# A change to a kernel

A Trainium2 kernel in Tile. Each change is traced through the code before it is run; then its result is given, and at the end why.

## The inputs

From the reference program:

~~~python
D_MODEL = 1024
BATCH = 1
SEQ = 512
DEPTH = 1
CHUNK = 64
Q_BLOCK = 128
MEM_LEN = 256
MIX_WIDTH = D_MODEL
FOX_WIDTH = MIX_WIDTH // 2
FOX_HEAD_DIM = 64
FOX_HEADS = FOX_WIDTH // FOX_HEAD_DIM
GLA_WIDTH = MIX_WIDTH - FOX_WIDTH
GLA_HEADS = 4
GLA_VALUE_DIM = GLA_WIDTH // GLA_HEADS
GLA_KEY_DIM = GLA_VALUE_DIM // 2
GLA_KEY_WIDTH = GLA_HEADS * GLA_KEY_DIM
GLA_GATE_RANK = 16
GLA_TAU = 16.0
XATTN_HEADS = 4
XATTN_HEAD_DIM = D_MODEL // XATTN_HEADS
D_FF = 4 * D_MODEL
EPS = 1e-6
IN_SIZES = (FOX_WIDTH, FOX_WIDTH, FOX_WIDTH, FOX_HEADS,
            GLA_KEY_WIDTH, GLA_KEY_WIDTH, GLA_WIDTH, GLA_GATE_RANK, GLA_WIDTH)
IN_WIDTH = sum(IN_SIZES)
DEPTH_2 = 2
N_A_LAYERS = DEPTH_2 // 2
N_B_LAYERS = DEPTH_2 - N_A_LAYERS
CONV_WIDTH = 31
HEAD_DIM = 64
N_HEADS = D_MODEL // HEAD_DIM
N_KV_HEADS = N_HEADS // 4
GROUP = N_HEADS // N_KV_HEADS
WINDOW = 128
BLOCK = 128
N_BUCKETS = 32
MAX_DISTANCE = 128
D_FF_2 = -(-8 * D_MODEL // (3 * 256)) * 256
NEG_INF = -1e30
def setup_inputs(seed=0):
    out = dict(first_inputs(seed))
    for name, value in second_inputs(seed + 1).items():
        if name != "x":
            out[name + "_2"] = value
    return out
def setup_inputs(seed=0):
    import zlib
    import numpy as np
    out = dict(_drawn_inputs(seed))
    spreads = {}
    factors = {'fox_b_f': 2.769,
     'fox_q_norm_g': 8.0,
     'fox_k_norm_g': 8.0,
     'gla_b_gate': 8.0,
     'gla_out_norm_g': 6.251,
     'norm_xattn_g': 8.0,
     'norm_mem_g': 8.0,
     'xattn_q_norm_g': 8.0,
     'xattn_k_norm_g': 8.0,
     'norm_mlp_g': 3.053,
     'conv_b_pw1_2': 49.09,
     'conv_b_dw_2': 27.128,
     'conv_ln_b_2': 53.76,
     'conv_b_pw2_2': 33.712,
     'norm_kv_2': 28.008,
     'sinks_2': 32.184,
     'norm_ffn_2': 8.0,
     'conv_ln_g_2': 8.0,
     'rel_bias_2': 3.026}
    for name, (base, spread) in spreads.items():
        noise = np.random.default_rng([zlib.crc32(name.encode()), seed]).standard_normal(out[name].shape)
        drawn = base * np.exp(spread * noise) if base else spread * noise
        out[name] = __import__('jax').numpy.asarray(drawn.astype(out[name].dtype))
    for name, factor in factors.items():
        out[name] = (out[name] * factor).astype(out[name].dtype)
    return out
~~~

## The kernel

This version passes the check below. Parts that the changes do not touch are left out, as marked.

~~~python
import math
from contextlib import ExitStack
import numpy as np
import concourse.bass as bass
import concourse.tile as tile
from concourse import bass_utils, mybir
from concourse._compat import with_exitstack
F32 = mybir.dt.float32
F32R = mybir.dt.float32r
BF16 = mybir.dt.bfloat16
I32 = mybir.dt.int32
U8 = mybir.dt.uint8
AF = mybir.ActivationFunctionType
ALU = mybir.AluOpType
AX = mybir.AxisListType
PSUM = bass.MemoryType.PSUM
DRAM = bass.MemoryType.DRAM
P = 128
D = 1024
S = 512
NT = D // P
NB = S // P
M = 256
DFF2 = 2816
NF2 = DFF2 // P
EPS = 1e-6
NEG = -1e30
TAPS = 31
PAD = TAPS - 1
FQ, FK, FV, FF, GQ, GK, GV, GLR, GR = 0, 512, 1024, 1536, 1544, 1800, 2056, 2568, 2584
COLS = {}
_n = 0
for _name, _w in [
    ("g_mix", 8), ("g_xat", 8), ("g_mem", 8), ("g_mlp", 8), ("g_mix0", 8), ("g_mix1", 8),
    ("g_ffn0", 8), ("g_ffn1", 8), ("g_kv", 8), ("g_fin", 8), ("b_pw1", 16), ("b_dw", 8),
    ("ln_g", 8), ("ln_b", 8), ("b_pw2", 8), ("b_gate", 2), ("g_gla", 4), ("g_fq", 1),
    ("g_fk", 1), ("g_xq", 2), ("g_xk", 2), ("b_f", 1), ("sinks", 16), ("w_dw", 8 * TAPS),
    ("rel", 16), ("w_g2", 256),
]:
    COLS[_name] = (_n, _w)
    _n += _w
NCOL = _n
PAIRS = [(t, 4 + t) for t in range(4)] + [(8 + t, 12 + t) for t in range(4)]
HPERM = [h for pair in PAIRS for h in pair]
FBLK = [8, 7, 7]
CUT = [(3, 19)] * 7 + [(10, 24)]
def t5_bucket_onehot():
    max_exact = 16
    d = np.arange(128)
    ratio = np.log(np.maximum(d, 1).astype(np.float32) / np.float32(max_exact)) / np.float32(
        math.log(128 / max_exact))
    large = max_exact + (ratio.astype(np.float32) * np.float32(16)).astype(np.int32)
    b = np.where(d < max_exact, d, np.minimum(large, 31))
    oh = np.zeros((P, 384), np.float32)
    for dd in range(128):
        oh[b[dd], 255 - dd] = 1.0
    neg = np.full((P, 384), NEG, np.float32)
    neg[:, 128:256] = 0.0
    return oh, neg
def shape_constants():
    ident = np.eye(P, dtype=np.float32)
    ones = np.ones((P, P), np.float32)
    q = np.arange(P)
    causal = np.where(q[None, :] <= q[:, None], 0.0, NEG).astype(np.float32)
    glam = ((q[:, None] // 64 == q[None, :] // 64) & (q[:, None] <= q[None, :])).astype(np.float32)
    reset = np.ones((P, S), np.float32)
    reset[:, ::64] = 0.0
    sel = np.zeros((P, 8), np.float32)
    for h in range(8):
# ... lines 70 to 72 left out
        sel[96 + h, h] = 1.0
    oh, neg = t5_bucket_onehot()
    return np.concatenate([ident, ones, causal, glam, reset, sel, oh, neg], axis=1)
KC = {"ident": (0, 128), "ones": (128, 128), "causal": (256, 128), "glam": (384, 128),
      "reset": (512, 512), "sel": (1024, 8), "oh": (1032, 384), "neg": (1416, 384)}
PHASES = ["mix", "xattn", "mlp", "conv", "ffn0", "band", "ffn1"]
def weight_plan(phases):
    r = lambda a, n: list(range(a, a + n))
    fm = lambda w, cols, r0=0, nk=8: ("fm", w, r0, nk, cols)
    tm = lambda w, c0: [("tm", w, 0, 4, r(c0, 512)), ("tm", w, 512, 4, r(c0, 512))]
    plan = []
    for ph in phases:
        if ph == "mix":
            first = r(FF, 8) + [-1] * 24 + r(GLR, 16) + [-1] * 80
            cols = first + r(GK, 256) + r(GQ, 256) + r(GR, 512) + [-1] * 128
            plan += [fm("w_in", cols[i * 256:(i + 1) * 256]) for i in range(5)]
            for c in (GV, FK, FV, FQ):
                plan += tm("w_in", c)
            for c in (0, 512, 1024, 1536) if "xattn" in phases else ():
                plan += tm("xattn_wkv", c)
            plan += [fm("w_out", r(i * 256, 256)) for i in range(4)]
        elif ph == "xattn":
            plan += [fm("xattn_wq", r(i * 256, 256)) for i in range(4)]
            plan += [fm("xattn_wo", r(i * 256, 256)) for i in range(4)]
        elif ph == "mlp":
            for fb in range(4):
                plan += [fm("mlp_w1", r(fb * 1024 + i * 256, 256)) for i in range(4)]
                plan += [fm("mlp_w2", r(i * 256, 256), fb * 1024) for i in range(4)]
        elif ph == "conv":
            plan += [fm("conv_w_pw1_2", r(i * 128, 128) + r(D + i * 128, 128)) for i in range(8)]
            plan += [fm("conv_w_pw2_2", r(i * 256, 256)) for i in range(4)]
        elif ph in ("ffn0", "ffn1"):
            l = int(ph[-1])
# ... lines 106 to 117 left out
def pack_weights(inp, plan):
    out = np.zeros((len(plan), P, 2048), np.float32)
    cache = {}
    def get(w):
        if w not in cache:
            if isinstance(w, tuple):
                cache[w] = np.asarray(inp[w[0]])[w[1]]
            else:
                a = np.asarray(inp[w])
                cache[w] = a[0] if a.ndim == 3 else a
        return cache[w]
    qr = [h * 64 + i for h in HPERM for i in range(64)]
    for u, (kind, w, r0, nk, cols) in enumerate(plan):
# ... lines 131 to 137 left out
def pack_cols(inp):
    c = np.zeros((P, NCOL), np.float32)
    def put(name, a):
        o, w = COLS[name]
        assert a.shape[1] == w, (name, a.shape)
        c[:a.shape[0], o:o + w] = a
    fmv = lambda v: np.asarray(v).reshape(-1, P).T
    A = lambda n: np.asarray(inp[n])
# ... lines 146 to 174 left out
def drive(main, filler):
    due = 0.0
    for want in main:
        due += want
        while due > 0:
            step = next(filler, None)
            if step is None:
                due = 0.0
                break
            due -= step
    return filler
def drain(filler):
    for _ in filler:
        pass
class Builder:
    def __init__(self, ctx, tc, phases, xT, memT, wst, cst, kst, out):
# ... lines 191 to 193 left out
        pool = lambda name, bufs=1, **k: ctx.enter_context(tc.tile_pool(name=name, bufs=bufs, **k))
# ... lines 195 to 202 left out
        self.u_loaded = 0
        self.u_split = 0
        self.u_used = 0
        self.raw, self.spl = {}, {}
        self.n = 0
    def nm(self, s):
        self.n += 1
        return f"{s}_{self.n}"
    def tmp(self, shape=None, dt=F32, name="t"):
        return self.tp.tile(shape or [P, S], dt, tag="t2k", name=self.nm(name))
    def small(self, shape, dt=F32, name="s"):
        return self.sp.tile(shape, dt, tag="small", name=self.nm(name), bufs=24)
    def bank(self, name="ps"):
        return self.pp.tile([P, S], F32, tag="ps", name=self.nm(name))
    def act_quad(self, name, halves=(0, 1)):
        a = {}
        for h in halves:
            for part in "HL":
                t = self.ap_.tile([P, 4, S], F32R, tag="a8", name=self.nm(name + part))
                a["q" + part, h] = t
                for k in range(4):
                    a[part, 4 * h + k] = t[:, k, :]
        return a
    @staticmethod
    def kt(a, part, k):
        return a[part, k]
    def col(self, name, i=0, n=1):
        o, w = COLS[name]
        return self.cst[:, o + i:o + i + n]
    def usize(self, u):
        kind, w, r0, nk, cols = self.plan[u]
        return nk, len(cols)
    def load(self, parts=None, i=0):
        u = self.u_loaded
        if u >= len(self.plan):
            return
        nk, c = self.usize(u)
        n = nk * c
        t = self.wp.tile([P, 2048], F32, tag="raw", name=self.nm("raw"))
        self.nc.sync.dma_start(out=t[:, :n], in_=self.wst[u, :, :n])
        self.raw[u] = t
        self.u_loaded += 1
    def open_unit(self):
        u = self.u_split
        nk, c = self.usize(u)
        H = self.wp.tile([P, 2048], F32R, tag="wH", name=self.nm("wH"))
        L = self.wp.tile([P, 2048], F32R, tag="wL", name=self.nm("wL"))
        view = lambda t: t[:, :nk * c].rearrange("p (k c) -> p k c", c=c)
        self.spl[u] = (view(H), view(L), nk)
        self.u_split += 1
        return H, L
    def split_cols(self, raw, H, L, s):
        self.nc.scalar.copy(H[:, s], raw[:, s])
        self.nc.vector.tensor_tensor(L[:, s], raw[:, s], H[:, s].bitcast(F32), ALU.subtract)
    def split(self):
        u = self.u_split
        if u >= len(self.plan):
            return
        while self.u_loaded <= u:
            self.load()
        nk, c = self.usize(u)
        raw = self.raw.pop(u)
        H, L = self.open_unit()
        self.split_cols(raw, H, L, slice(0, nk * c))
    def unit(self):
        u = self.u_used
        while self.u_split <= u:
            self.split()
        self.u_used += 1
        while self.u_loaded <= u + 2 and self.u_loaded < len(self.plan):
            self.load()
        if self.u_split <= u + 1:
            self.split()
        return self.spl.pop(u)
    def mm3(self, out, aH, aL, bH, bL, start, stop):
        mm = self.nc.tensor.matmul
        mm(out, lhsT=aH, rhs=bH, start=start, stop=False)
        mm(out, lhsT=aH, rhs=bL, start=False, stop=False)
        mm(out, lhsT=aL, rhs=bH, start=False, stop=stop)
    def fm_steps(self, ps, W, ct, x, ks, first, last, n=S):
        H, L, nk = W
        cs = slice(ct * P, (ct + 1) * P)
        for k in ks:
            self.mm3(ps[:, :n], H[:, k, cs], L[:, k, cs], self.kt(x, "H", k)[:, :n],
                     self.kt(x, "L", k)[:, :n], k == first, k == last)
            yield 0.65
    def fm_gen(self, W, ct, x, done):
        nk = W[2]
        ps = self.bank("mm")
        yield from self.fm_steps(ps, W, ct, x, range(nk), 0, nk - 1)
        done(ps)
    def fm(self, W, ct, x):
        out = []
        drain(self.fm_gen(W, ct, x, out.append))
        return out[0]
    def tm_gen(self, x, nb, evac):
        banks = [self.bank("mm") for _ in range(nb)]
        for half in range(2):
            H, L, nk = self.unit()
            for b in range(nb):
                ts = slice(b * P, (b + 1) * P)
                for k in range(4):
                    kk = half * 4 + k
# ... lines 306 to 310 left out
    def kouter(self, x, prepare):
        W = []
        ps = [self.bank("mm") for _ in range(4)]
        for k in range(4):
            prepare(k)
            if not W:
                W = [self.unit(), self.unit()] if self.u_used else self.first_units(2)
            for c in range(4):
                drain(self.fm_steps(ps[c], W[c // 2], c % 2, x, [k], 0, 7))
        for k in range(4, 8):
            prepare(k)
        return ps, lambda c: drain(self.fm_steps(ps[c], W[c // 2], c % 2, x, range(4, 8), 0, 7))
    def newton(self, v, n, out=None):
        nc = self.nc
        y = out if out is not None else self.small([P, n])
        i = self.small([P, n], I32)
        t = self.small([P, n])
        nc.vector.tensor_scalar(i, v.bitcast(I32), 1, None, ALU.arith_shift_right)
        nc.vector.tensor_scalar(y.bitcast(I32), i, -1, 0x5F3759DF, ALU.mult, ALU.add)
        for _ in range(3):
            nc.vector.tensor_tensor(t, y, y, ALU.mult)
            nc.vector.scalar_tensor_tensor(t, t, -0.5, v, ALU.mult, ALU.mult)
            nc.vector.scalar_tensor_tensor(y, t, 1.5, y, ALU.add, ALU.mult)
        return y
    def ssq_add(self, tiles_seen, src, n=S, eng=None):
        nc = self.nc
        if tiles_seen == 0:
            self.ssq = self.sp.tile([P, S], F32, tag="ssq", name=self.nm("ssq"), bufs=2)
            nc.scalar.activation(self.ssq[:, :n], src, AF.Square)
        else:
            q = self.tmp(name="sq")
            nc.scalar.activation(q[:, :n], src, AF.Square)
            (eng or nc.gpsimd).tensor_tensor(self.ssq[:, :n], self.ssq[:, :n], q[:, :n], ALU.add)
    def token_sums(self, src, n=S):
        nb = n // P
        ps = self.bank()
        for j in range(nb):
            self.nc.tensor.matmul(ps[:, j:j + 1], lhsT=src[:, j * P:(j + 1) * P], rhs=self.ones[:, 0:1],
                                  start=True, stop=True)
        return ps[:, :nb]
    def rms_col(self, n=S):
        nc = self.nc
        nb = n // P
        s = self.token_sums(self.ssq, n)
        v = self.small([P, nb])
        nc.vector.tensor_scalar(v, s, 1.0 / D, EPS, ALU.mult, ALU.add)
        r = self.sp.tile([P, nb], F32, tag="rcol", name=self.nm("rcol"), bufs=3)
        self.newton(v, nb, r)
        return r
    def bcast_ps(self, r, nb):
        nc = self.nc
        dg = self.tmp([P, nb, P], name="dg")
        ps = self.bank()
        for j in range(nb):
            nc.vector.tensor_scalar(dg[:, j, :], self.ident, r[:, j:j + 1], None, ALU.mult)
        nc.tensor.matmul(ps[:, :nb * P], lhsT=self.ones, rhs=dg.rearrange("p a b -> p (a b)"), start=True, stop=True)
        return ps
    def bcast(self, r, nb):
        ps = self.bcast_ps(r, nb)
        rb = self.sp.tile([P, S], F32, tag="rbc", name=self.nm("rbc"), bufs=2)
        self.nc.scalar.copy(rb[:, :nb * P], ps[:, :nb * P])
        return rb
    def split_gain(self, x, k, src, gcol, n=S):
        H, L = self.kt(x, "H", k)[:, :n], self.kt(x, "L", k)[:, :n]
        self.nc.scalar.activation(H, src, AF.Copy, scale=gcol)
        self.nc.vector.scalar_tensor_tensor(L, src, gcol, H.bitcast(F32), ALU.mult, ALU.subtract)
    def split_ap(self, H, L, src):
        self.nc.scalar.copy(H, src)
        self.nc.vector.tensor_tensor(L, src, H.bitcast(F32), ALU.subtract)
    def split_plain(self, x, k, src):
        self.split_ap(x["H", k], x["L", k], src)
    def add_h(self, t, ps, bias=None):
        nc = self.nc
        if bias is None:
            nc.vector.tensor_tensor(self.h[:, t, :], ps, self.h[:, t, :], ALU.add)
        else:
            nc.vector.scalar_tensor_tensor(self.h[:, t, :], ps, bias, self.h[:, t, :], ALU.add, ALU.add)
    def finish_h(self, t):
        if t == 0 and self.gnext:
            self.x = self.act_quad("x")
        if self.gnext:
            self.split_gain(self.x, t, self.h[:, t, :], self.col(self.gnext, t))
            self.ssq_add(t, self.h[:, t, :])
        elif self.phases[-1] == "ffn1":
            self.ssq_add(t, self.h[:, t, :], eng=self.nc.vector)
            self.nc.scalar.activation(self.h[:, t, :], self.h[:, t, :], AF.Copy, scale=self.col("g_fin", t))
    def first_units(self, n):
        us = []
        for u in range(n):
            us.append(self.spl.pop(u))
            self.u_used += 1
        return us
    def build(self):
# ... lines 404 to 406 left out
        self.cst = self.cp.tile([P, NCOL], F32, name="cst")
        self.kst = self.cp.tile([P, 512], F32, name="kst")
        self.h = self.hp.tile([P, NT, S], F32, name="h")
        self.ident = self.kst[:, 0:128]
        self.ones = self.kst[:, 128:256]
# ... lines 412 to 416 left out
        for u in range(2):
            raws.append(self.wp.tile([P, 2048], F32, tag="raw", name=self.nm("raw")))
# ... lines 419 to 431 left out
        def prepare(k):
            if k in self.prepared:
                return
            self.prepared.add(k)
            self.finish_h(k)
            if k % 2 == 0:
                for u in range(2):
                    nk, c = self.usize(u)
                    if k < nk:
                        self.split_cols(raws[u], *hl[u], slice(k * c, min(k + 2, nk) * c))
# ... lines 442 to 453 left out
    def final(self):
        nc = self.nc
        if self.phases[-1] == "ffn1":
            r = self.rms_col()
            rb = self.bcast_ps(r, 4)
            for k in range(NT):
                o = self.tmp(name="o")
                nc.vector.tensor_tensor(o, self.h[:, k, :], rb, ALU.mult)
                (nc.sync, nc.scalar)[k % 2].dma_start(out=self.out[:, k, :], in_=o)
        else:
            nc.sync.dma_start(out=self.out, in_=self.h)
    def project(self, y, bias=None, early=None):
        tiles = {}
        units = []
        def finish(t):
            self.add_h(t, tiles[t], None if bias is None else self.col(bias, t))
            self.finish_h(t)
        def pre(ks, n):
            for t in range(n):
                if t % 2 == 0:
                    units.append(self.unit())
                tiles[t] = self.bank("mm")
                yield from self.fm_steps(tiles[t], units[t // 2], t % 2, y, ks, ks[0], None)
        def rest(done_ks):
            ks = [k for k in range(8) if k not in done_ks]
            n = len(tiles)
            for t in range(8):
                if t >= n:
                    if t % 2 == 0:
                        units.append(self.unit())
                    tiles[t] = self.fm(units[t // 2], t % 2, y)
                else:
                    drain(self.fm_steps(tiles[t], units[t // 2], t % 2, y, ks, None, ks[-1]))
                finish(t)
        return pre, rest
    def tm_rows(self, ps, r):
        o = self.tmp(name="row")
        self.nc.scalar.activation(o, ps, AF.Copy, scale=r)
        return o
# ... lines 493 to 508 left out
    def transposes(self, x):
        ps = self.bank().rearrange("p (a b) -> p a b", b=P)
        for t in range(4):
            self.nc.tensor.transpose(ps[:, t, :], x[:, t * P:(t + 1) * P], self.ident)
        return ps
    def logsig(self, ps, bias, n, rows=P):
        nc = self.nc
        a, g = self.tmp(name="lsa")[:rows, :n], self.tmp(name="lsg")[:rows, :n]
        nc.scalar.activation(a, ps, AF.Abs, bias=bias)
        nc.scalar.activation(a, a, AF.Exp, scale=-1.0)
        nc.scalar.activation(a, a, AF.Ln, bias=1.0)
        nc.vector.tensor_scalar(g, ps, bias, 0.0, ALU.add, ALU.min)
        nc.vector.tensor_tensor(g, g, a, ALU.subtract)
        return g
    def ph_mix(self, ph):
        nc, tc = self.nc, self.tc
        p1 = self.scope.enter_context(tc.tile_pool(name="p1", bufs=1))
        gfn, self.gnext = self.gnext, self.gfirst
        E = {}
        sel = p1.tile([P, 8], F32R, name="sel")
# ... lines 529 to 531 left out
        idb, cab = p1.tile([P, P], BF16, name="idb"), p1.tile([P, P], BF16, name="cab")
        nc.vector.tensor_copy(idb, self.ident)
        nc.vector.tensor_copy(cab, self.causal)
        gm = p1.tile([P, P], U8, name="gm")
        nc.vector.tensor_copy(gm, self.glam)
        fv = p1.tile([P, 4, S], F32, name="fv")
        chl = p1.tile([P, S], F32R, name="chl")
        nc.gpsimd.memset(chl.bitcast(F32), 0.0)
        qk, rows = {}, {"fk": [], "fq": []}
        def turn(nm):
            o = self.ap_.tile([P, 4, S], F32, tag="a8", name=self.nm(nm))
            qk[nm] = o
            if nm == "fq":
                gs = self.small([P, 1])
                nc.vector.tensor_scalar(gs, self.col("g_fq"), 0.125, None, ALU.mult)
            else:
                gs = self.col("g_fk")
            for b in range(4):
                ps = self.transposes(rows[nm][b])
                nc.scalar.activation(o[:, :, b * P:(b + 1) * P], ps, AF.Copy, scale=gs)
        with tc.tile_pool(name="pg", bufs=1) as pool:
# ... lines 553 to 557 left out
            def dense():
                yield from put("fk")
                self.head_norm(rows["fk"], 8, 64)
                yield from tm(lambda b, ps: nc.scalar.activation(fv[:, b, :], ps, AF.Copy, scale=r[:, b:b + 1]))
# ... lines 562 to 567 left out
        self.px = self.scope.enter_context(tc.tile_pool(name="px", bufs=1))
        pre, rest = self.project(y)
        def dense2():
            if "xattn" in self.phases:
                yield from self.memory_kv()
            yield from pre(range(4, 8), 3)
# ... lines 574 to 585 left out
        def scores(i):
            h, b = items[i]
            t, j = h // 2, h % 2
            n = (b + 1) * P
            rs, cs = slice(j * 64, j * 64 + 64), slice(j * 64, j * 64 + 40)
            ps = self.bank("fs")
            nc.tensor.matmul(ps[:, :n], lhsT=qk["fq"][rs, t, b * P:n], rhs=qk["fk"][rs, t, :n], start=True, stop=False)
            nc.tensor.matmul(ps[:, :n], lhsT=sel[cs, h:h + 1].to_broadcast([40, P]), rhs=chl[cs, :n],
                             start=False, stop=False)
            nc.tensor.matmul(ps[:, b * P:n], lhsT=idb, rhs=cab, start=False, stop=True)
            probs[i] = self.softmax(ps[:, :n], n)
        def turn(i):
            h, b = items[i]
            n = (b + 1) * P
            ps = self.bank("ft")
            p = probs.pop(i)
            for kb in range(b + 1):
                nc.tensor.transpose(ps[:, kb * P:(kb + 1) * P], p[:, kb * P:(kb + 1) * P], self.ident)
            pt = self.tmp(name="pt")
            (nc.vector.tensor_copy if b == 3 else nc.scalar.copy)(pt[:, :n], ps[:, :n])
            pts[i] = pt
        def values(i):
            h, b = items[i]
            t, j = h // 2, h % 2
            rs = slice(j * 64, j * 64 + 64)
            if t not in po:
                po[t] = self.bank("fo")
            pt = pts.pop(i)
            for kb in range(b + 1):
                nc.tensor.matmul(po[t][rs, b * P:(b + 1) * P], lhsT=fv[:, kb, h * 64:(h + 1) * 64],
                                 rhs=pt[:, kb * P:(kb + 1) * P], start=kb == 0, stop=kb == b)
            if j == 1 and b == 0:
                self.split_plain(y, t, po[t])
# ... lines 619 to 627 left out
    def gla_front(self, pool, chl, E):
        nc = self.nc
        T = lambda shape, name, dt=F32: pool.tile(shape, dt, name=name)
# ... lines 631 to 635 left out
        rb = self.bcast(r, 4)
        more(1)
        W = {}
        def tile_fm(i):
            if i < 4:
                if i >= 2:
                    more(i)
                return ps4[i]
            if i % 2 == 0:
                W[0] = self.unit()
            return self.fm(W[0], i % 2, x)
# ... lines 647 to 649 left out
        def ev_k(t):
            ps = ps4[1 + t]
            gk = self.tmp(name="gk")
            nc.vector.tensor_tensor(gk, ps, rb, ALU.mult)
            gks.append(gk)
# ... lines 655 to 668 left out
        for t in range(2):
# ... lines 670 to 673 left out
            bc.append(pool.tile([P, S], F32, name=f"bc{t}"))
            nc.vector.tensor_tensor_scan(bc[t], reset, g, 0.0, ALU.mult, ALU.add)
        kd, qd = T([P, 2, S], "kd"), T([P, 2, S], "qd")
# ... lines 677 to 708 left out
        gv = self.ap_.tile([P, 4, S], F32, tag="a8", name="gv")
        drain(self.tm_gen(x, 4, lambda b, ps: nc.scalar.activation(gv[:, b, :], ps, AF.Copy, scale=r[:, b:b + 1])))
        E.update(r=r, kd=kd, qd=qd, k2t=k2t, dec=dec, sg=sg, gv=gv)
    def gla_back(self, pool, gm, E):
        nc = self.nc
        kd, qd, k2t, dec, sg, gv = (E[n] for n in ("kd", "qd", "k2t", "dec", "sg", "gv"))
        sprev = self.ap_.tile([P, 2, 8, P], F32, tag="a8", name="sprev")
# ... lines 716 to 718 left out
        def scores(bp, j):
            rs = slice(j * 64, j * 64 + 64)
            att = pool.tile([P, 2, 2, P], F32, tag="att", name=self.nm("att"), bufs=4)
            nc.gpsimd.memset(att, 0.0)
            ps = self.bank().rearrange("p (a t c) -> p a t c", a=2, t=2)
            for a in range(2):
                ts = slice((2 * bp + a) * P, (2 * bp + a + 1) * P)
                for t in range(2):
                    nc.tensor.matmul(ps[:, a, t, :], lhsT=kd[rs, t, ts], rhs=qd[rs, t, ts], start=True, stop=True)
            nc.vector.copy_predicated(att, gm.unsqueeze(1).unsqueeze(1).to_broadcast([P, 2, 2, P]), ps)
            atts[bp, j] = att
# ... lines 730 to 749 left out
        on = []
# ... lines 751 to 781 left out
    def softmax(self, ps, n):
        nc = self.nc
        m, s = self.small([P, 1]), self.small([P, 1])
        nc.vector.reduce_max(m, ps, axis=AX.X, negate=True)
        p = self.tmp(name="p")
        nc.scalar.activation(p[:, :n], ps, AF.Exp, bias=m, accum_out=s)
        nc.vector.reciprocal(s, s)
        nc.vector.tensor_scalar(p[:, :n], p[:, :n], s, None, ALU.mult)
        return p
    def memory_kv(self):
        nc = self.nc
        keep = self.ssq
        raw = []
# ... lines 795 to 799 left out
        for part in "HL":
            t = self.ap_.tile([P, 8, M], F32R, tag="a8", name=self.nm("mx"))
# ... lines 802 to 807 left out
        gqk = self.px.tile([P, 2], F32, name="gqk")
        nc.vector.tensor_tensor(gqk, self.col("g_xq", 0, 2), self.col("g_xk", 0, 2), ALU.mult)
        kx = self.px.tile([P, 8, M], F32, name="kx")
        vx = self.px.tile([P, 2, D], F32, name="vx")
        self.kx, self.vx = kx, vx
        rm = [None]
        def put(rows):
            def ev(b, ps):
                if rm[0] is None:
                    rm[0] = self.rms_col(M)
                rows.append(self.tm_rows(ps, rm[0][:, b:b + 1]))
            return ev
        rows = [[], []]
        def turn(g):
            for b in range(2):
                ps = self.transposes(rows[g][b])
                for j in range(2):
                    nc.scalar.activation(kx[:, 4 * g + j:4 * g + 4:2, b * P:(b + 1) * P], ps[:, j::2, :], AF.Copy,
                                         scale=gqk[:, j:j + 1])
# ... lines 827 to 834 left out
    def ph_xat(self, ph):
# ... lines 836 to 839 left out
        st = {}
        with tc.tile_pool(name="p3", bufs=2) as pool:
            r2 = pool.tile([P, 4], F32, name="r2", bufs=1)
            r16 = pool.tile([P, 4], F32, name="r16", bufs=1)
            qs, rqs = {}, {}
            def queries(hd):
                W = self.unit()
                q = pool.tile([P, 2, S], F32, tag="q", name=self.nm("q"))
# ... lines 848 to 850 left out
                    def done(ps):
                        nc.scalar.copy(q[:, i, :], ps)
                        s = self.tmp(name="xsq")
                        nc.scalar.activation(s, ps, AF.Square)
                        sq.append(s)
# ... lines 856 to 862 left out
            def factors(hd):
                sm = self.token_sums(st[hd])
                v = self.small([P, 4])
                nc.vector.tensor_tensor(v, sm, r2, ALU.mult)
                nc.vector.tensor_scalar(v, v, 1.0 / 256, EPS, ALU.mult, ALU.add)
                rq = pool.tile([P, 4], F32, tag="rq", name=self.nm("rq"))
                self.newton(v, 4, rq)
                nc.vector.tensor_tensor(rq, rq, r16, ALU.mult)
                rqs[hd] = rq
# ... lines 872 to 891 left out
            def turn(hd, bp):
                p = probs.pop((hd, bp))
                ps = self.bank("xt").rearrange("p (k a b) -> p k a b", k=2, a=2)
                for kb in range(2):
                    for j in range(2):
                        nc.tensor.transpose(ps[:, kb, j, :], p[:, j, kb * P:(kb + 1) * P], self.ident)
                pt = self.tmp([P, 2, 2, P], name="xpt")
                (nc.vector.tensor_copy if bp else nc.scalar.copy)(pt, ps)
                pts[hd, bp] = pt.rearrange("p k a b -> p k (a b)")
            def values(hd, bp):
                pt = pts.pop((hd, bp))
                if bp == 0:
                    pos[hd] = [self.bank("xo") for _ in range(2)]
                for dh in range(2):
                    c = hd * 256 + dh * P
                    o = pos[hd][dh][:, bp * 256:(bp + 1) * 256]
                    for kb in range(2):
                        nc.tensor.matmul(o, lhsT=vx[:, kb, c:c + P], rhs=pt[:, kb, :], start=kb == 0, stop=kb == 1)
                    if bp == 1:
                        self.split_plain(y, 2 * hd + dh, pos[hd][dh])
# ... lines 912 to 926 left out
            for hd in range(4):
                f = queries(hd + 1) if hd < 3 else pre(range(6), 3)
                drain(drive(attend(hd), f))
            rest(range(6))
    def ph_mlp(self, ph):
        nc = self.nc
        x = self.x
        rb = None
        for fb in range(4):
            hid = self.act_quad("hid")
            for u in range(4):
                W = self.unit()
                for i in range(2):
                    ps = self.fm(W, i, x)
                    if rb is None:
                        rb = self.rms_late()
                    t = self.tmp(name="u")
                    nc.vector.scalar_tensor_tensor(t, ps, 0.0, rb, ALU.max, ALU.mult)
                    nc.scalar.activation(t, t, AF.Square)
                    self.split_plain(hid, 2 * u + i, t)
            self.down(hid, fb == 3)
    def rms_late(self):
        return self.bcast(self.rms_col(), 4)
    def down(self, hid, last):
        for u in range(4):
            W = self.unit()
            for i in range(2):
                t = 2 * u + i
                self.add_h(t, self.fm(W, i, hid))
                if last:
                    self.finish_h(t)
    def ph_ffn(self, ph):
        nc = self.nc
        x = self.x
        rb = None
        for bi, n in enumerate(FBLK):
            hid = self.act_quad("hid")
            for j in range(n):
                W = self.unit()
                pg = self.fm(W, 0, x)
                if rb is None:
                    rb = self.rms_late()
                g = self.tmp(name="g")
                nc.vector.tensor_tensor(g, pg, rb, ALU.mult)
                nc.scalar.activation(g, g, AF.Silu)
                nc.gpsimd.tensor_tensor(g, g, rb, ALU.mult)
                pu = self.fm(W, 1, x)
                nc.vector.tensor_tensor(g, pu, g, ALU.mult)
                self.split_plain(hid, j, g)
            self.down(hid, bi == 2)
    def ph_con(self, ph):
        nc, tc = self.nc, self.tc
        x = self.x
        st = {}
        with tc.tile_pool(name="pc", bufs=1) as pool:
            neg = pool.tile([P, P], F32, name="neg")
            nc.gpsimd.memset(neg, -1.0 / P)
            ys = [pool.tile([P, S], F32, name=f"cy{t}") for t in range(NT)]
            wd = lambda t, k: self.col("w_dw", t * TAPS + k)
            glus = {}
            psum_of, side = {}, {}
            sums = self.bank("cs")
            def gate(t, pa, pg):
                rb = st["rb"]
                a = self.tmp(name="ca")
                g = self.tmp(name="cg")
                nc.vector.tensor_tensor(g, pg, rb, ALU.mult)
                nc.vector.tensor_tensor(a, pa, rb, ALU.mult)
                nc.scalar.activation(g, g, AF.Sigmoid, bias=self.col("b_pw1", 8 + t))
                glu = pool.tile([P, PAD + S], F32, tag="glu", name=self.nm("glu"), bufs=3)
                nc.gpsimd.memset(glu[:, :PAD], 0.0)
                nc.vector.scalar_tensor_tensor(glu[:, PAD:], a, self.col("b_pw1", t), g, ALU.add, ALU.mult)
                glus[t] = glu
            def taps_pe(t, ks):
                pc = self.bank("pc")
                for i, k in enumerate(ks):
                    dg = pool.tile([P, P], F32, tag="dgw", name=self.nm("dgw"), bufs=6)
                    nc.scalar.activation(dg, self.ident, AF.Copy, scale=wd(t, k))
                    nc.tensor.matmul(pc, lhsT=dg, rhs=glus[t][:, k:k + S], start=i == 0, stop=t < 2 and i == len(ks) - 1)
                psum_of[t] = pc
            def centre(t):
                nc.tensor.matmul(psum_of[t], lhsT=neg, rhs=st["y0"], start=False, stop=True)
            def taps_side(t, kd):
                glu = glus[t]
                y2 = pool.tile([P, S], F32, tag="cyb", name=self.nm("cyb"), bufs=2)
                nc.scalar.activation(y2, glu[:, kd:kd + S], AF.Identity, scale=wd(t, kd), bias=self.col("b_dw", t))
                for k in range(kd + 1, TAPS):
                    pr = pool.tile([P, S], F32, tag="cpr", name=self.nm("cpr"), bufs=3)
                    nc.scalar.activation(pr, glu[:, k:k + S], AF.Copy, scale=wd(t, k))
                    nc.gpsimd.tensor_tensor(y2, y2, pr, ALU.add)
                side[t] = y2
            def taps(t, kp, kd):
                y, glu = ys[t], glus[t]
                y3 = pool.tile([P, S], F32, tag="cyc", name=self.nm("cyc"), bufs=2)
                acc = {0: psum_of[t], 1: None}
                dst = {0: y, 1: y3}
                for n, k in enumerate(range(kp, kd)):
                    c = (n + 1) % 2
                    g = glu[:, k:k + S]
                    if acc[c] is None:
                        nc.vector.tensor_scalar(dst[c], g, wd(t, k), None, ALU.mult)
                    else:
                        nc.vector.scalar_tensor_tensor(dst[c], g, wd(t, k), acc[c], ALU.mult, ALU.add)
                    acc[c] = dst[c]
                nc.gpsimd.tensor_tensor(side[t], side[t], y3, ALU.add)
                nc.vector.tensor_tensor(y, y, side[t], ALU.add)
                if t == 0:
                    st["y0"] = pool.tile([P, S], F32, name="y0")
                    nc.gpsimd.tensor_copy(st["y0"], y)
            def centre_late():
                pm = self.bank("pm")
                nc.tensor.matmul(pm, lhsT=neg, rhs=st["y0"], start=True, stop=True)
                for t in range(2):
                    nc.vector.tensor_tensor(ys[t], ys[t], pm, ALU.add)
            def stats(t):
                q = self.tmp(name="cq")
                nc.scalar.activation(q, ys[t], AF.Square)
                for i, src in enumerate((ys[t], q)):
                    for j in range(4):
                        nc.tensor.matmul(sums[:, 4 * i + j:4 * i + j + 1], lhsT=src[:, j * P:(j + 1) * P],
                                         rhs=self.ones[:, 0:1], start=t == 0 and i == 0 and j == 0,
                                         stop=t == NT - 1 and i == 1 and j == 3)
            cut = lambda t: CUT[t]
            for t in range(NT + 3):
                if t < NT:
                    W = self.unit()
                    pa = self.fm(W, 0, x)
                    if t == 0:
                        st["rb"] = self.rms_late()
                if 0 < t <= NT:
                    taps_pe(t - 1, range(cut(t - 1)[0]))
                    if t > 2:
                        centre(t - 1)
                if t < NT:
                    pg = self.fm(W, 1, x)
                    gate(t, pa, pg)
                    taps_side(t, cut(t)[1])
                if 0 < t <= NT:
                    taps(t - 1, *cut(t - 1))
                if t == 3:
                    centre_late()
                if t > 2:
                    stats(t - 3)
            mv = self.small([P, 8])
            nc.vector.tensor_scalar(mv, sums[:, :8], 1.0 / D, None, ALU.mult)
            v = self.small([P, 4])
            nc.vector.tensor_tensor(v, mv[:, :4], mv[:, :4], ALU.mult)
            nc.vector.tensor_tensor(v, mv[:, 4:], v, ALU.subtract)
            nc.vector.tensor_scalar(v, v, EPS, None, ALU.add)
            rl = self.newton(v, 4)
            nm = self.small([P, 4])
            nc.vector.scalar_tensor_tensor(nm, mv[:, :4], -1.0, rl, ALU.mult, ALU.mult)
            R = self.bcast(rl, 4)
            Q = self.bcast(nm, 4)
            yy = self.act_quad("yc")
            def prepare(t):
                nc.vector.tensor_tensor(ys[t], ys[t], R, ALU.mult)
                (nc.gpsimd if t % 3 == 2 else nc.vector).tensor_tensor(ys[t], ys[t], Q, ALU.add)
                nc.scalar.activation(ys[t], ys[t], AF.Silu, bias=self.col("ln_b", t), scale=self.col("ln_g", t))
                self.split_plain(yy, t, ys[t])
            ps4, more = self.kouter(yy, prepare)
            for t in range(NT):
# ... lines 1089 to 1091 left out
                else:
                    if t % 2 == 0:
                        W = self.unit()
                    ps = self.fm(W, t % 2, yy)
                self.add_h(t, ps, self.col("b_pw2", t))
                self.finish_h(t)
    def rel_table(self):
        nc = self.nc
        oh, ng = self.tmp([P, 384], name="oh"), self.tmp([P, 384], name="ng")
        nc.scalar.dma_start(out=oh, in_=self.kst_d[:, KC["oh"][0]:KC["oh"][0] + 384])
        nc.scalar.dma_start(out=ng, in_=self.kst_d[:, KC["neg"][0]:KC["neg"][0] + 384])
        ps = self.bank()
        o = COLS["rel"][0]
        nc.tensor.matmul(ps[:16, :384], lhsT=self.cst[:32, o:o + 16], rhs=oh[:32, :], start=True, stop=True)
        t = self.tmp([P, 384], name="rt")
        nc.vector.tensor_tensor(t[:16, :], ps[:16, :384], ng[:16, :], ALU.add)
        rel = self.dp.tile([16, P, 384], F32, name="rel")
        nc.scalar.dma_start(out=rel, in_=t[:16, :].unsqueeze(1).to_broadcast([16, P, 384]))
        return bass.AP(rel.tensor, rel.offset + 127, [[383, P], [384 * P, 16], [1, M]])
    def ph_ban(self, ph):
        nc, tc = self.nc, self.tc
        xkv = self.x
        with tc.tile_pool(name="p8", bufs=1) as pool:
            bias = pool.tile([P, 16, M], F32, name="bias")
            kk = pool.tile([P, 2, S], F32, name="kk")
            vv = pool.tile([P, 4, M], F32, name="vv")
            xq = self.act_quad("xq")
            W = self.unit()
            ps = [self.fm(W, i, xkv) for i in range(2)]
            for k in range(NT):
                self.split_gain(xq, k, self.h[:, k, :], self.col("g_mix1", k))
            r = self.rms_col()
            nc.scalar.dma_start(out=bias, in_=self.rel_table())
            H, L, _ = self.unit()
            for b in range(4):
                pv = self.bank("mm")
                ts = slice(b * P, (b + 1) * P)
                for k in range(8):
# ... lines 1130 to 1135 left out
            r8 = pool.tile([P, 4], F32, name="r8")
            nc.vector.tensor_scalar(r8, r, 0.125, None, ALU.mult)
            qs = {}
            def queries(u):
                W = self.unit()
                q = pool.tile([P, 2, S], F32, tag="q", name=self.nm("q"), bufs=2)
                qs[u] = q
                for i in range(2):
                    yield from self.fm_gen(W, i, xq, lambda ps: nc.scalar.copy(q[:, i, :], ps))
# ... lines 1145 to 1148 left out
            def items():
                for u in range(4):
                    for b in range(4):
                        for j in range(2):
                            yield u, b, j
# ... lines 1154 to 1180 left out
            rest(range(4))
    def band_scores(self, st, item, qs, kk, bias, r8):
        nc = self.nc
        u, b, j = item
# ... lines 1185 to 1211 left out
        st["probs"][item] = s
    def band_turn(self, st, item):
        nc = self.nc
        u, b, j = item
        s = st["probs"].pop(item)
        kbs = [1] if b == 0 else [0, 1]
        ps = self.bank("bt").rearrange("p (k a b) -> p k a b", k=2, a=2)
        for kb in kbs:
            for i in range(2):
                nc.tensor.transpose(ps[:, kb, i, :], s[:, i, kb * P:(kb + 1) * P], self.ident)
        pt = self.tmp([P, 2, 2, P], name="bpt")
        (nc.vector.tensor_copy if j else nc.scalar.copy)(pt[:, kbs[0]:], ps[:, kbs[0]:])
        st["pts"][item] = pt.rearrange("p k a b -> p k (a b)")
    def band_values(self, st, item, vv, y):
        nc = self.nc
        u, b, j = item
# ... lines 1228 to 1243 left out
def tile_kernel(ctx, tc, phases, xT, memT, wst, cst, kst, out):
    b = Builder(ctx, tc, phases, xT, memT, wst, cst, kst, out)
    b.scope = ctx.enter_context(ExitStack())
    with tc.manual_schedule(engines={mybir.EngineType.PE}):
        b.build()
def pack(inputs, phases):
    f = np.float32
    fmx = lambda a, n: np.ascontiguousarray(np.asarray(a)[0].T.reshape(NT, P, n).transpose(1, 0, 2))
    return {
        "in_x_dram": fmx(inputs["x"], S),
        "in_mem_dram": fmx(inputs["mem"], M),
        "in_w_dram": pack_weights(inputs, weight_plan(phases)),
        "in_cst_dram": pack_cols(inputs),
        "in_kst_dram": shape_constants(),
    }
def program(arrays, phases):
    import concourse.bacc as bacc
    nc = bacc.Bacc("TRN2", target_bir_lowering=False, num_devices=1)
    args = [nc.dram_tensor(n, a.shape, mybir.dt.from_np(a.dtype), kind="ExternalInput").ap()
            for n, a in arrays.items()]
    args.append(nc.dram_tensor("out_0_dram", (P, NT, S), F32, kind="ExternalOutput").ap())
    with tile.TileContext(nc) as tc:
        tile_kernel(tc, phases, *args)
    return nc
def kernel(**inputs):
    arrays = pack(inputs, PHASES)
    nc = program(arrays, PHASES)
    r = bass_utils.run_bass_kernel_spmd(nc, [arrays], core_ids=[0])
    y = np.asarray(r.results[0]["out_0_dram"])
    return np.ascontiguousarray(y.transpose(2, 1, 0).reshape(1, S, D))
~~~

## The check

Each version is built for the chip and then run in the instruction-level simulator with its race detector on. The run must end, and the outputs must be finite and agree with the reference within bounds. A version can fail by a data race, a semaphore race, a deadlock, NaN or inf, wrong values, a read of memory that it has not written, or a refusal by the build. The simulator fills memory that was never written with NaN and refuses most reads of bytes that still belong to an earlier tile. Tile gives a tile its slot at its first write; tiles of one tag take their slots in the order in which the code first writes them, while other ready work may be reordered; a deadlock over slots is found when the kernel is built.

## Change 1, to the kernel above

~~~diff
--- before.py
+++ after.py
@@ -255,6 +255,10 @@
         self.nc.scalar.copy(H[:, s], raw[:, s])
         self.nc.vector.tensor_tensor(L[:, s], raw[:, s], H[:, s].bitcast(F32), ALU.subtract)
     def split(self):
+        self.split_high()
+        self.split_low()
+    def split_high(self):
+        self.low = None
         u = self.u_split
         if u >= len(self.plan):
             return
@@ -263,15 +267,20 @@
         nk, c = self.usize(u)
         raw = self.raw.pop(u)
         H, L = self.open_unit()
-        self.split_cols(raw, H, L, slice(0, nk * c))
-    def unit(self):
+        n = nk * c
+        self.nc.scalar.copy(H[:, :n], raw[:, :n])
+        self.low = lambda: self.nc.vector.tensor_tensor(L[:, :n], raw[:, :n], H[:, :n].bitcast(F32), ALU.subtract)
+    def split_low(self):
+        if self.low:
+            self.low()
+    def unit(self, ahead=True):
         u = self.u_used
         while self.u_split <= u:
             self.split()
         self.u_used += 1
         while self.u_loaded <= u + 2 and self.u_loaded < len(self.plan):
             self.load()
-        if self.u_split <= u + 1:
+        if ahead and self.u_split <= u + 1:
             self.split()
         return self.spl.pop(u)
     def mm3(self, out, aH, aL, bH, bL, start, stop):
@@ -982,14 +991,13 @@
             neg = pool.tile([P, P], F32, name="neg")
             nc.gpsimd.memset(neg, -1.0 / P)
             ys = [pool.tile([P, S], F32, name=f"cy{t}") for t in range(NT)]
+            y0 = pool.tile([P, S], F32, name="y0")
             wd = lambda t, k: self.col("w_dw", t * TAPS + k)
-            glus = {}
-            psum_of, side = {}, {}
+            glus, psum_of, side, diag = {}, {}, {}, {}
             sums = self.bank("cs")
             def gate(t, pa, pg):
                 rb = st["rb"]
-                a = self.tmp(name="ca")
-                g = self.tmp(name="cg")
+                a, g = self.tmp(name="ca"), self.tmp(name="cg")
                 nc.vector.tensor_tensor(g, pg, rb, ALU.mult)
                 nc.vector.tensor_tensor(a, pa, rb, ALU.mult)
                 nc.scalar.activation(g, g, AF.Sigmoid, bias=self.col("b_pw1", 8 + t))
@@ -997,30 +1005,34 @@
                 nc.gpsimd.memset(glu[:, :PAD], 0.0)
                 nc.vector.scalar_tensor_tensor(glu[:, PAD:], a, self.col("b_pw1", t), g, ALU.add, ALU.mult)
                 glus[t] = glu
+            def diagonals(t, ks):
+                for k in ks:
+                    dg = pool.tile([P, P], F32, tag="dgw", name=self.nm("dgw"), bufs=10)
+                    nc.scalar.activation(dg, self.ident, AF.Copy, scale=wd(t, k))
+                    diag[t, k] = dg
             def taps_pe(t, ks):
-                pc = self.bank("pc")
-                for i, k in enumerate(ks):
-                    dg = pool.tile([P, P], F32, tag="dgw", name=self.nm("dgw"), bufs=6)
-                    nc.scalar.activation(dg, self.ident, AF.Copy, scale=wd(t, k))
-                    nc.tensor.matmul(pc, lhsT=dg, rhs=glus[t][:, k:k + S], start=i == 0, stop=t < 2 and i == len(ks) - 1)
-                psum_of[t] = pc
-            def centre(t):
-                nc.tensor.matmul(psum_of[t], lhsT=neg, rhs=st["y0"], start=False, stop=True)
-            def taps_side(t, kd):
+                pc = psum_of[t] = self.bank("pc")
+                for k in ks:
+                    nc.tensor.matmul(pc, lhsT=diag.pop((t, k)), rhs=glus[t][:, k:k + S], start=k == 0,
+                                     stop=t < 2 and k == ks[-1])
+                if t > 1:
+                    nc.tensor.matmul(pc, lhsT=neg, rhs=y0, start=False, stop=True)
+            def taps_side(t, ks):
                 glu = glus[t]
-                y2 = pool.tile([P, S], F32, tag="cyb", name=self.nm("cyb"), bufs=2)
-                nc.scalar.activation(y2, glu[:, kd:kd + S], AF.Identity, scale=wd(t, kd), bias=self.col("b_dw", t))
-                for k in range(kd + 1, TAPS):
-                    pr = pool.tile([P, S], F32, tag="cpr", name=self.nm("cpr"), bufs=3)
+                y2 = side[t] = pool.tile([P, S], F32, tag="cyb", name=self.nm("cyb"), bufs=2)
+                nc.scalar.activation(y2, glu[:, ks[0]:ks[0] + S], AF.Identity, scale=wd(t, ks[0]),
+                                     bias=self.col("b_dw", t))
+                for k in ks[1:]:
+                    pr = pool.tile([P, S], F32, tag="cpr", name=self.nm("cpr"), bufs=4)
                     nc.scalar.activation(pr, glu[:, k:k + S], AF.Copy, scale=wd(t, k))
                     nc.gpsimd.tensor_tensor(y2, y2, pr, ALU.add)
-                side[t] = y2
-            def taps(t, kp, kd):
+            def taps_main(t, ks, between):
                 y, glu = ys[t], glus[t]
-                y3 = pool.tile([P, S], F32, tag="cyc", name=self.nm("cyc"), bufs=2)
-                acc = {0: psum_of[t], 1: None}
-                dst = {0: y, 1: y3}
-                for n, k in enumerate(range(kp, kd)):
+                y3 = self.tmp(name="cyc")
+                acc, dst = {0: psum_of[t], 1: None}, {0: y, 1: y3}
+                for n, k in enumerate(ks):
+                    if n == len(ks) // 2:
+                        between()
                     c = (n + 1) % 2
                     g = glu[:, k:k + S]
                     if acc[c] is None:
@@ -1028,14 +1040,13 @@
                     else:
                         nc.vector.scalar_tensor_tensor(dst[c], g, wd(t, k), acc[c], ALU.mult, ALU.add)
                     acc[c] = dst[c]
-                nc.gpsimd.tensor_tensor(side[t], side[t], y3, ALU.add)
+                nc.vector.tensor_tensor(y, y, y3, ALU.add)
                 nc.vector.tensor_tensor(y, y, side[t], ALU.add)
                 if t == 0:
-                    st["y0"] = pool.tile([P, S], F32, name="y0")
-                    nc.gpsimd.tensor_copy(st["y0"], y)
-            def centre_late():
+                    nc.scalar.copy(y0, y)
+            def centre_first():
                 pm = self.bank("pm")
-                nc.tensor.matmul(pm, lhsT=neg, rhs=st["y0"], start=True, stop=True)
+                nc.tensor.matmul(pm, lhsT=neg, rhs=y0, start=True, stop=True)
                 for t in range(2):
                     nc.vector.tensor_tensor(ys[t], ys[t], pm, ALU.add)
             def stats(t):
@@ -1044,29 +1055,37 @@
                 for i, src in enumerate((ys[t], q)):
                     for j in range(4):
                         nc.tensor.matmul(sums[:, 4 * i + j:4 * i + j + 1], lhsT=src[:, j * P:(j + 1) * P],
-                                         rhs=self.ones[:, 0:1], start=t == 0 and i == 0 and j == 0,
+                                         rhs=self.ones[:, 0:1], start=t == 2 and i == 0 and j == 0,
                                          stop=t == NT - 1 and i == 1 and j == 3)
-            cut = lambda t: CUT[t]
-            for t in range(NT + 3):
-                if t < NT:
-                    W = self.unit()
-                    pa = self.fm(W, 0, x)
-                    if t == 0:
-                        st["rb"] = self.rms_late()
-                if 0 < t <= NT:
-                    taps_pe(t - 1, range(cut(t - 1)[0]))
-                    if t > 2:
-                        centre(t - 1)
-                if t < NT:
-                    pg = self.fm(W, 1, x)
-                    gate(t, pa, pg)
-                    taps_side(t, cut(t)[1])
-                if 0 < t <= NT:
-                    taps(t - 1, *cut(t - 1))
-                if t == 3:
-                    centre_late()
-                if t > 2:
-                    stats(t - 3)
+            with tc.manual_schedule():
+                diagonals(0, range(CUT[0][0]))
+                for t in range(NT + 1):
+                    if t < NT:
+                        W = self.unit(ahead=False)
+                        pa = self.fm(W, 0, x)
+                        if t == 0:
+                            st["rb"] = self.rms_late()
+                    if t:
+                        taps_pe(t - 1, range(CUT[t - 1][0]))
+                    if t < NT:
+                        pg = self.fm(W, 1, x)
+                        gate(t, pa, pg)
+                        if t + 1 < NT:
+                            diagonals(t + 1, range(CUT[t + 1][0]))
+                        self.split_high()
+                    if t == 5:
+                        centre_first()
+                    late = {4: [2], 5: [3], 6: [0, 4], 7: [1, 5], 8: [6, 7]}.get(t, [])
+                    for i in late:
+                        if i < 7:
+                            stats(i)
+                    if t < NT:
+                        taps_side(t, range(CUT[t][1], TAPS))
+                    if t:
+                        taps_main(t - 1, range(*CUT[t - 1]), self.split_low if t < NT else lambda: None)
+                    else:
+                        self.split_low()
+                stats(7)
             mv = self.small([P, 8])
             nc.vector.tensor_scalar(mv, sums[:, :8], 1.0 / D, None, ALU.mult)
             v = self.small([P, 4])
~~~

### Trace

1. Hunks in order.
 - `split` becomes `split_high` (ACT copy into `H`) plus `split_low` (DVE subtract into `L`, kept in `self.low`). Tags `raw`, `wH`, `wL`.
 - `unit` gains `ahead=True`; with False it does not split unit u+1.
 - `y0` is allocated at the start of `ph_con`; a dict `diag` is new.
 - `gate`: cosmetic only.
 - `diagonals(t, ks)` takes the ACT products out of `taps_pe`; tag `dgw` goes from 6 to 10 slots.
 - `taps_pe` pops from `diag` and absorbs `centre`.
 - `taps_side` takes a range; `cpr` goes from 3 to 4 slots.
 - `taps_main`: `y3` moves from tag `cyc` to `t2k`, `between()` is called midway, the `y3` addition goes from GpSimd to DVE, and the `y0` copy goes to ACT.
 - `centre_late` becomes `centre_first`, run at t == 5; `stats` starts its PSUM group at t == 2.
 - The loop is reordered and put under `tc.manual_schedule()`.

2. Split bookkeeping. Is every `L` written before a matmul reads it? The phase before conv calls `unit()` with `ahead=True`, so conv unit 0 is already split on entry. At t=0, `unit(ahead=False)` finds it split, `self.split_high()` opens conv unit 1, and `self.split_low()` in the else branch writes its `L`. At t=3, `split_high` opens unit 4 and `taps_main(2, ..., self.split_low)` calls it at n = 8 of 16. At t=7 the first unit of `conv_w_pw2_2` is opened, and its low half is written at n = 8 of `taps_main(6)`. At t=8 the callback does nothing. Each low half is issued exactly once, and the lambda keeps its own `raw`, `H`, `L`. `if self.low: self.low()` closes the ordinary path.

3. Statistics. Does one `start` still precede all other columns of the bank? The table gives 2, 3, then 0, 4, then 1, 5, then 6 (the 7 is skipped by `i < 7`), and `stats(7)` after the loop. The first call is `stats(2)` at t=4, whose i=0, j=0 matmul has `start`; the others find their bits clear and overwrite, or accumulate on later tiles. The Trainium skill states this for one `first_mm` in a bank with disjoint columns. Eight tiles are each counted once.

4. Centring. `y0` is written by `nc.scalar.copy(y0, y)` in `taps_main(0)` at t=1. Its first reader is `taps_pe(2)` at t=3. `centre_first` at t=5 adjusts `ys[0]`, `ys[1]`, whose statistics come at t=6 and t=7. `stats(i)` otherwise reads `ys[i]` from `taps_main(i)`, run at iteration i+1: `stats(5)` at 7 follows iteration 6, and `stats(6)` at 8 follows iteration 7. The order of code holds.

5. Operands and space. `taps_main` keeps one PSUM input per DVE instruction: `psum_of[t]` as the accumulator of the second tap, with `g` in SBUF. GpSimd touches only `y2` and `pr`, in SBUF. Space: `dgw` +4 × 512 B = +2048, `cpr` +2048, `cyc` −4096; net 0 bytes per partition. The build has no new reason to refuse on space.

6. Ring slots of `glu` and `cyb`. `glu[t]` is written at iteration t and last read by `taps_main(t)` at t+1, so two are live against `bufs=3`. `side[t]` is written in iteration t before `taps_main(t-1)` frees `side[t-1]`: two live against `bufs=2`, with `side[t-2]` freed by `taps_main(t-2)` in iteration t-1. Neither blocks. The slot counts of `t2k` and `ps` stand in `__init__`, which is left out.

7. Ring slots of `dgw`. How many diagonals are live when `diagonals(t + 1, ...)` is written? The lines are `diagonals(t + 1, range(CUT[t + 1][0]))` in iteration t, and `diag.pop((t, k))` read by `taps_pe(t)` in iteration t+1. The diagonals of tile t are therefore still unread when those of tile t+1 are made.
 - t=0: diag(0) has 3 and diag(1) has 3; 6 of 10.
 - t=3: diag(2) was consumed earlier in the iteration, diag(3) has 3, diag(4) has 3; 6 of 10.
 - t=6: diag(5) was consumed by `taps_pe(5)`, diag(6) has 3 unread. `CUT = [(3, 19)] * 7 + [(10, 24)]`, so `CUT[7][0]` is 10. Demand is 3 + 10 = 13 against 10 slots.
 The products k=0..6 of tile 7 find slots. k=7 can be written only once a diagonal of tile 6 is released, that is, after a matmul of `taps_pe(6)`.

8. Can `taps_pe(6)` run while ACT waits at diagonal (7, 7)? On PE the code order at t=7 is `W = self.unit(ahead=False)`, `pa = self.fm(W, 0, x)`, then `taps_pe(t - 1, ...)`, which is `taps_pe(6)`. PE was already in code order through the outer `manual_schedule(engines={PE})`. `fm(W, 0, x)` reads `H` of conv unit 7. That unit is opened at t=6 by `self.split_high()`, whose write is `self.nc.scalar.copy(H[:, :n], raw[:, :n])` on ACT. In iteration 6 this line comes after `diagonals(7, ...)`.

9. Is ACT bound to that order? The loop is under `tc.manual_schedule()` with no engine set, whereas the outer one names PE only; read as written, the inner one fixes all engines, ACT included. The cycle is then: ACT product (7, 7) waits for a `dgw` slot held by diag(6); its release waits for a matmul of `taps_pe(6)`; PE stands before it at `fm` of unit 7; that needs the ACT copy in `split_high`, behind product (7, 7).

10. Could something else break the cycle? The `while self.u_split <= u` in `unit` does nothing at t=7, as unit 7 was opened at t=6. The matmul for `pg` at t=6 precedes `gate(6)` and does not touch diag(6). `taps_pe(5)` has already given its three slots back and they are counted among the seven free ones. No other reader or early release of diag(6) is printed. Under the former version the product and its matmul alternated in one loop with 6 slots, and ACT was not named in the manual schedule.

11. Weighing. The arithmetic, the PSUM group, the first writes and the space close. The `dgw` count at t=6 does not: 13 live tiles meet 10 slots, and the release lies behind a copy queued after the waiting product. It depends on no timing once ACT keeps code order. The one reservation is that the bare `manual_schedule()` is taken to cover all engines; if ACT could still be reordered, the copy could pass the blocked product. The forecast is a deadlock over slots, found when the kernel is built.

Verdict before the run: it deadlocks (chance of passing: 12 in 100).

### Result

The version deadlocked.

~~~text
DeadlockException: Deadlock detected!
Tile raw_1068_6620 (needed by I-6621, InstDMACopy from kernel.py::242) is waiting for a slot of tag 'raw' of pool 'w' (bufs=2); all of that tag's slots are held by raw_1007_6314, raw_1034_6457.
Tile dgw_1048_6536 (needed by I-6537, InstActivation from kernel.py::1011) is waiting for a slot of tag 'dgw' of pool 'pc' (bufs=10); all of that tag's slots are held by dgw_1014_6379, dgw_1015_6381, dgw_1016_6383, dgw_1041_6522, dgw_1042_6524, dgw_1043_6526, dgw_1044_6528, dgw_1045_6530, dgw_1046_6532, dgw_1047_6534.
If the tiles on a line above must be live at the same time, raise bufs= for their tag or give some of them another tag.
  line 1289, in kernel: nc = program(arrays, PHASES)
  line 1284, in program: with tile.TileContext(nc) as tc:
~~~

## Trying a fix

Steps 7 to 10 found it: dgw_1014 to dgw_1016 are tile 6's diagonals, dgw_1041 to dgw_1047 tile 7's first seven, and dgw_1048 is (7, 7). raw_1068 follows. `taps_pe(t)` runs at t+1, so making `diagonals(t)` at t suffices, within 10 slots.

~~~diff
--- before.py
+++ after.py
@@ -1059,5 +1059,4 @@
                                          stop=t == NT - 1 and i == 1 and j == 3)
             with tc.manual_schedule():
-                diagonals(0, range(CUT[0][0]))
                 for t in range(NT + 1):
                     if t < NT:
@@ -1071,6 +1070,5 @@
                         pg = self.fm(W, 1, x)
                         gate(t, pa, pg)
-                        if t + 1 < NT:
-                            diagonals(t + 1, range(CUT[t + 1][0]))
+                        diagonals(t, range(CUT[t][0]))
                         self.split_high()
                     if t == 5:
~~~

In code order `taps_pe(t - 1)` now reads its diagonals before `diagonals(t, ...)` writes any, so at most 3 are live for tiles 0 to 6 and 10 for tile 7, against 10 slots. The copy of unit 7 no longer stands behind a product that awaits tile 6. Space is unchanged. The remaining risk is a fault hidden so far, such as the left-out slot counts of `t2k` and `ps` under the strict order. Chance of passing: 84 in 100.

The patched version passed the check.

The run confirms that the build no longer deadlocks and that outputs agree with the reference; nothing was run on a chip. The patch cures the fault for the check and keeps the separate `diagonals` pass. It gives up part of the lookahead: tile t's products come one iteration later, after `gate(t)`. Raising `dgw` to `bufs=13` is another place to mend, untested, for 1536 bytes more per partition.

## Why change 1 failed

A slot is freed only after the last use of its tile, here the matmul that reads the diagonal, so a queue that keeps code order must not wait for a slot whose release needs work queued behind it. The rule is the builder's; the counts come from the code and the message. Before the change each product was followed at once by its matmul in `taps_pe`, so 6 slots sufficed.

On a chip. The build stops while the instructions are being ordered, so no program exists and nothing reaches a chip.

The trace in hindsight. The forecast was right. Steps 7 and 8 decided it, and the message confirms their count. One sentence of step 5 is too narrow, without effect on the verdict: it says that GpSimd touches only `y2` and `pr`, but GpSimd also runs `nc.gpsimd.memset(glu[:, :PAD], 0.0)` in `gate` and the memset of `neg`, both in SBUF. Step 9 rested on a reading of the bare `manual_schedule()` as covering ACT; the deadlock supports that reading, though the message does not print the order. The trace did not name the `raw` line of the message. Steps 2 to 6 found no fault that would fail the check, and the patched version, which keeps the lines they examine, passed; step 6 left the `t2k` and `ps` slot counts open because `__init__` is left out, and in the patched version they sufficed.

To carry over. When a change produces tiles one iteration ahead of their reader, add the unread tiles of this iteration to those of the next at every trip, the odd last entry of a table included, and compare the sum with `bufs`. Then check whether the release lies behind an instruction queued after the blocked write.
